# A change to a kernel

A Trainium2 kernel in raw Bass. Each change is traced through the code before it is run; then its result is given, and at the end why.

## The inputs

From the reference program:

~~~python
D_MODEL = 1024
BATCH = 1
SEQ = 512
DEPTH = 1
EPS = 1e-6
CHUNK = 128
SSD_INNER = D_MODEL
SSD_HEADDIM = 64
SSD_HEADS = SSD_INNER // SSD_HEADDIM
SSD_GROUPS = 2
SSD_STATE = 128
SSD_CONV = 4
SSD_CONV_DIM = SSD_INNER + 2 * SSD_GROUPS * SSD_STATE
LRU_WIDTH = D_MODEL
LRU_BLOCKS = 4
LRU_BLOCK = LRU_WIDTH // LRU_BLOCKS
LRU_CONV = 4
LRU_C = 8.0
RET_HEADS = 4
RET_QK_DIM = D_MODEL // (2 * RET_HEADS)
RET_V_DIM = D_MODEL // RET_HEADS
RET_WIDTH = RET_HEADS * RET_V_DIM
ROPE_BASE = 10000.0
FFN_DIM = 3 * D_MODEL
FFN_CONV = 3
N_BRANCHES = 3
IN_SPLITS = (SSD_INNER, SSD_CONV_DIM, SSD_HEADS, LRU_WIDTH, LRU_WIDTH,
             RET_HEADS * RET_QK_DIM, RET_HEADS * RET_QK_DIM, RET_WIDTH, RET_WIDTH,
             N_BRANCHES * D_MODEL)
IN_PROJ_DIM = sum(IN_SPLITS)
DEPTH_2 = 2
N_A_LAYERS = DEPTH_2 // 2
N_B_LAYERS = DEPTH_2 - N_A_LAYERS
D_FF = 2816
FFN_HALF = 0.5
MEM_TOKENS = 256
MEM_HEADS = 4
MEM_HEAD_DIM = 64
MEM_WIDTH = MEM_HEADS * MEM_HEAD_DIM
def setup_inputs(seed=0):
    out = dict(first_inputs(seed))
    for name, value in second_inputs(seed + 1).items():
        if name != "x":
            out[name + "_2"] = value
    return out
def setup_inputs(seed=0):
    import zlib
    import numpy as np
    out = dict(_drawn_inputs(seed))
    spreads = {}
    factors = {'ssd_conv_b': 2.708,
     'ssd_norm': 3.94,
     'lru_b_a': 8.0,
     'lru_b_i': 8.0,
     'norm_ffn': 2.726,
     'ffn_conv_b': 3.8,
     'mem_norm_g_2': 8.0,
     'g_mem_q_2': 8.0,
     'g_mem_k_2': 8.0,
     'g_q_lora_2': 8.0,
     'g_q_nope_2': 8.0,
     'g_q_rope_2': 8.0,
     'kv_norm_g_2': 8.0,
     'g_ckv_2': 8.0,
     'g_k_nope_2': 8.0,
     'g_k_rope_2': 8.0}
    for name, (base, spread) in spreads.items():
        noise = np.random.default_rng([zlib.crc32(name.encode()), seed]).standard_normal(out[name].shape)
        drawn = base * np.exp(spread * noise) if base else spread * noise
        out[name] = __import__('jax').numpy.asarray(drawn.astype(out[name].dtype))
    for name, factor in factors.items():
        out[name] = (out[name] * factor).astype(out[name].dtype)
    return out
~~~

## The kernel

This version passes the check below. Parts that the changes do not touch are left out, as marked.

~~~python
from contextlib import ExitStack
import numpy as np
import concourse.bass as bass
from concourse import mybir
F32 = mybir.dt.float32
F32R = mybir.dt.float32r
I32 = mybir.dt.int32
ALU = mybir.AluOpType
ACT = mybir.ActivationFunctionType
AX = mybir.AxisListType
P = 128
S = 512
D = 1024
DT = D // P
CH = S // P
EPS = 1e-6
KB = 8
RAW, HL = 4, 2
BANKS = 4
AUX = 4
SSD_HEADS, SSD_P, SSD_GROUPS = 16, 64, 2
XBC = 12
LRU_BLOCKS, LRU_C = 4, 8.0
RET_HEADS, RET_DK = 4, 128
# ... lines 25 to 47 left out
        self.n, self.t, self.s, self.panels, self.tiles, self.units = n, t, s, panels, tiles, units
def schedule():
    out, n, t, s = {}, 0, 0, 0
    for name, panels, tiles, units in STAGES:
# ... lines 52 to 54 left out
ST, PANELS = schedule()
# ... lines 56 to 60 left out
def split_count(n):
    return sum(split_by_pool(m) == split_by_pool(n) for m in range(n + 1))
# ... lines 63 to 77 left out
    for rooted, (name, tiles, dim, cols, by_scalar, slots) in enumerate(SMALL_NORMS):
        n = SmallNorm()
        n.tiles, n.dim, n.cols, n.by_scalar, n.heads = tiles, dim, cols, by_scalar, P // dim if dim < P else 1
# ... lines 81 to 113 left out
        self.heads, self.chunks, self.u0, self.t0, self.width, self.scale = heads, chunks, u0, t0, width, scale
# ... lines 115 to 130 left out
        self.sem, self.n, self.reg = sem, 0, None
# ... lines 132 to 141 left out
def build(nc, A, out):
    with ExitStack() as ctx:
        def sb(stack, name, shape, dt=F32):
            return stack.enter_context(nc.sbuf_tensor(name, shape, dt))
        def sem(name):
            return ctx.enter_context(nc.semaphore(name))
# ... lines 148 to 150 left out
        h_hi = sb(ctx, "h_hi", [P, DT, S], F32R)
        h_lo = sb(ctx, "h_lo", [P, DT, S], F32R)
        x = sb(ctx, "x", [P, DT, S])
        stage = sb(ctx, "stage", [P, 2, S])
        tmp = sb(ctx, "tmp", [P, 4, S])
# ... lines 156 to 163 left out
        with ExitStack() as one:
            with ExitStack() as r1:
                xb = sb(r1, "xb", [P, DT, S])
                xb_hi = sb(r1, "xb_hi", [P, DT, S], F32R)
                xb_lo = sb(r1, "xb_lo", [P, DT, S], F32R)
# ... lines 169 to 186 left out
            with ExitStack() as r2:
                br_hi = sb(r2, "br_hi", [P, DT, S], F32R)
                br_lo = sb(r2, "br_lo", [P, DT, S], F32R)
                with ExitStack() as r3:
                    sg = sb(r3, "sg", [P, DT, S])
# ... lines 192 to 241 left out
        ps = ctx.enter_context(nc.psum_tensor("ps", [P, 8, S], F32))
# ... lines 243 to 245 left out
        half_rate, neg_rate, half_bias = small[:, 0:8], small[:, 64:72], (small[:, 48:56], small[:, 56:64])
# ... lines 247 to 249 left out
        states = [[tmp[:, 0], tmp[:, 1]], [tmp[:, 2], tmp[:, 3]], [spare[:, 0], spare[:, 1]]]
        x_squares = [tmp[:, k] for k in range(4)] + [stage[:, k] for k in range(2)] + [acc[:], spare[:, 0]]
        by_token = lambda ap: ap.rearrange("p a (b n) -> p (a b) n", n=MEM)
        mem1_hi, mem1_lo = by_token(h_hi[:, 4:8]), by_token(h_lo[:, 4:8])
        mem_k1, mem_v1 = (spare[:, j].rearrange("p (a n) -> p a n", n=MEM) for j in range(2))
        mem_vt1 = rstd[:].rearrange("p (a n) -> p a n", n=MEM)
        cq_hi, cq_lo = h_hi[:, 0:3], h_lo[:, 0:3]
# ... lines 257 to 261 left out
            def __getitem__(self, at):
                return self.first[:, at[1]] if at[1] < H2 else self.last[:, at[1] - H2]
        gain_loaded = sem("gain_loaded")
# ... lines 265 to 270 stand in the diff
        x_again = [sem(f"x_again{k}") for k in range(DT)]
        side_loaded = sem("side_loaded")
        out_stored = sem("out_stored")
# ... lines 274 to 277 left out
        panel_done = sem("panel_done")
        drained = sem("drained")
        posted = sem("posted")
        conv_done = sem("conv_done")
        dve_step = sem("dve_step")
# ... lines 283 to 302 left out
        grown_done = sem("grown_done")
# ... lines 304 to 331 left out
        mem_att = [
            Attention(mem_sems, MEM_HEADS, 2, 0, 0, all_keys, MEM_D ** -0.5, True, probs, p_tok, (ps[:, 5], ps[:, 6]),
# ... lines 334 to 340 left out
        mla_first = Attention(mla_sems, BESIDE, 1, 0, 0, causal_keys, QK_DIM ** -0.5, False, probs, p_tok,
                              (ps[:, 5], ps[:, 6]), (ps[:, 7],), (ps[:, 4],), 1, 144, lambda t: (h_hi[:, t], h_lo[:, t]))
        mla_rest = Attention(mla_sems, MLA_HEADS - BESIDE, 1, BESIDE * CH, BESIDE, causal_keys, QK_DIM ** -0.5, False, probs,
                             p_tok, (ps[:, 5], ps[:, 6], ps[:, 2], ps[:, 3]), (ps[:, 7], ps[:, 1]),
                             (ps[:, 0], ps[:, 4]), 2, 144, lambda t: (h_hi[:, BESIDE + t], h_lo[:, BESIDE + t]))
        assert mla_first.n == mem_att[1].n
        UNITS = [(of_mla, u) for u in range(mla_first.n) for of_mla in (False, True)]
        TAIL = 7
        IDENT, ONES = mat["ident"], mat["ones"]
        eps_col = small[:, 160:161]
# ... lines 351 to 356 stand in the diff
        GATES = {"f1_in": 12, "s0a_in": 36, "s0b_in": 58, "s1a_in0": 80, "s1a_in": 84, "s1b_in": 102}
        EARLY = {"s0a_in": 3}
        def repeat(eng, name, group, body, steps=None, peel=False, cut=None):
            times = ST[name].tiles // group
            tail = int(ST[name].n + ST[name].panels == PANELS)
# ... lines 362 to 381 left out
        def lo_of(n):
            return lo_by_pool if split_by_pool(n) else lo_ready
        block = ctx.enter_context(nc.Block())
        @block.sync
        def _(sp):
# ... lines 387 to 397 left out
            def load(n, i=None):
                sp.wait_ge(lo_of(n), at(split_count(n), i, RAW))
                src = wst[n + RAW] if i is None else wst[bass.ds(i * RAW + (n + RAW), 1)].rearrange("a p n -> (a p) n")
                sp.dma_start(raw[:, n % RAW], src).then_inc(w_loaded[n % RAW], 16)
# ... lines 402 to 412 left out
        def _(pool):
# ... lines 414 to 426 left out
            pool.wait_ge(posted, ST["br0"].s + 8)
            pool.dma_start(rope_r[:], A["rope_r"]).then_inc(side_loaded, 16)
            pool.wait_ge(side_loaded, 16)
            pool.dma_start(tmp[:], A["ret_decay"]).then_inc(side_loaded, 16)
            pool.wait_ge(side_loaded, 32)
            split_run("retention")
            for c in range(DT):
                pool.wait_ge(posted, ST["br2"].s + c + 1)
                k = c // 2 + RET_HEADS * (c % 2)
                pool.dma_start(x_in[:, k], A["x"][:, k]).then_inc(x_again[k], 16)
            pool.wait_ge(posted, ST["s0a_out"].s + 8)
# ... lines 438 to 441 left out
            pool.wait_ge(posted, ST["s1a_out"].s + 8)
# ... lines 443 to 448 left out
            for t in range(DT):
                pool.wait_ge(posted, last.s + t + 1)
# ... lines 451 to 453 left out
        def _(pe):
# ... lines 455 to 457 left out
            late = [0]
            def three(dst, hi_w, lo_w, hi_x, lo_x, first, last):
                nc.tensor.matmul(dst, hi_w, hi_x, start=first, stop=False)
                nc.tensor.matmul(dst, hi_w, lo_x, start=False, stop=False)
                return nc.tensor.matmul(dst, lo_w, hi_x, start=False, stop=last)
            def blocks(n, k):
                sl = slice(k * P, (k + 1) * P)
                return w_hi[:, n % HL, sl], w_lo[:, n % HL, sl]
            def bank_free(t, i=None, step=0):
                if t >= BANKS:
                    pe.wait_ge(drained, at(t - BANKS + 1, i, step))
            def tile_part(n, t, hi, lo, part, parts, ktiles, i=None, nstep=0, tstep=0, ready=None, cols=S, more=None,
                          between=None):
                pe.wait_ge(lo_of(n), at(split_count(n), i, nstep))
                if part == 0:
                    bank_free(t, i, tstep)
                ks = range(part * KB, min(part * KB + KB, ktiles))
                for k in ks:
                    if between and k == between[0]:
                        between[1]()
                    if ready:
                        pe.wait_ge(ready[0], ready[1](k))
                    if more and more[1](k):
                        pe.wait_ge(more[0], more[1](k))
                    mm = three(bank(t)[:, 0:cols], *blocks(n, k - part * KB), hi[:, k], lo[:, k],
                               k == 0, k == ktiles - 1)
                mm.then_inc(panel_done, 1)
            def gemm(name, hi, lo, ready=None, ktiles=KB, groups=None, after_first=None, more=None,
                     between=None):
                st, parts = ST[name], -(-ktiles // KB)
                def body(i, o):
                    first = i is not None or o == 0
                    for b in range(4):
                        for part in range(parts):
                            start = first and b == 0
                            tile_part(st.n + (4 * o + b) * parts + part, st.t + 4 * o + b, hi, lo, part, parts, ktiles,
                                      i, 4 * parts, 4, ready if start else None, more=more if start else None,
                                      between=between if start else None)
                        if after_first and i is None and o == b == 0:
                            after_first()
                if groups is None:
                    repeat(pe, name, 4, body, peel=after_first is not None)
                for o in groups or ():
                    body(None, o)
            def h_tile(k):
                return hs[0] - DT + k + 1
            def norm_sum(ready, value, cols=S, tiles=DT):
# ... lines 505 to 507 left out
                nc.tensor.matmul(ps[:, AUX, 0:cols], ONES, acc[:, 0:cols], start=True, stop=True).then_inc(ss_done, 1)
                norms[0] += 1
                hs[0] += tiles
            def late_sum(two=False):
                late[0] += DT
                norm_sum(tile_squared, late[0], tiles=0)
                if two:
                    nc.tensor.matmul(ps[:, AUX + 1], ONES, spare[:, 0], start=True, stop=True).then_inc(ss_done, 1)
# ... lines 516 to 538 left out
            def spread_norms(*names):
                for name in names:
# ... lines 541 to 543 left out
                    for c in range(n.cols // P):
                        for head in range(n.heads):
                            rows = slice(P // n.heads * head, P // n.heads * (head + 1))
# ... lines 547 to 567 left out
            def att_start(a, score, tiles):
                pe.wait_ge(aux_used, aux[0])
                pe.wait_ge(rms_done, norms[0])
                pe.wait_ge(drained, tiles)
# ... lines 572 to 595 left out
            def first_sum():
                pe.wait_ge(ones_loaded, 16)
                pe.wait_ge(squares_summed, 1)
                nc.tensor.matmul(ps[:, AUX], ONES, x_squares[0], start=True, stop=True).then_inc(ss_done, 1)
                norms[0] += 1
                hs[0] += DT
            st = ST["lru_x"]
            for j in range(DT):
                tile_part(st.n + j, st.t + j, u_hi, u_lo, 0, 1, KB, ready=(u_ready, lambda k: k + 1) if j == 0 else None,
                          between=(4, first_sum) if j == 2 else None)
            gemm("gate1", h_hi, h_lo, (h_ready, h_tile))
            st, conv0 = ST["lru"], 0
            pe.wait_ge(const_loaded, 32)
            for b in range(LRU_BLOCKS):
                n, t = st.n + 3 * b, st.t + 6 * b
# ... lines 611 to 623 stand in the diff
                st = ST["br1"]
                for j in range(first, last):
                    tile_part(st.n + j, st.t + j, br_hi, br_lo, 0, 1, KB,
                              ready=(posted, lambda k: ST["lru"].s + k + 1) if j == 0 else None)
# ... lines 628 to 670 left out
            def spread(hd):
                if hd >= 2:
                    pe.wait_ge(grown_done, hd - 1)
                sel = ident_r[0:16, hd:hd + 1].to_broadcast([16, P])
                dst = ps[:, 4 + hd % 2]
                nc.tensor.matmul(dst, sel, acs_hi[:], start=True, stop=False)
                nc.tensor.matmul(dst, sel, acs_lo[:], start=False, stop=True).then_inc(bcast_done, 1)
            def y_diag(hd):
                t, rows, feats = y_tile(hd // 2), slice(SSD_P * (hd % 2), SSD_P * (hd % 2) + SSD_P), slice(SSD_P * hd, SSD_P * hd + SSD_P)
                if hd % 2 == 0:
                    bank_free(t)
                pe.wait_ge(m_ready, hd + 1)
                for c in range(CH):
                    mm = nc.tensor.matmul(bank(t)[rows, P * c:P * c + P], xs_tok[:, c, feats],
                                          decay[:, hd % 4, P * c:P * c + P], start=True, stop=True)
                mm.then_inc(y_done, 1)
            def chunk_state(g, c, b):
                k = (CH - 1) * g + c
                pe.wait_ge(weighed, g + 1)
                if k >= 2:
# ... lines 691 to 719 stand in the diff
                if p:
                    y_carried(p - 1)
            y_carried(DT - 1)
            gemm("z", h_hi, h_lo, groups=(0, 1))
            gemm("v", h_hi, h_lo, groups=[0])
            norm_sum(posted, ST["z"].s + 8)
            gemm("v", h_hi, h_lo, groups=[1])
            gemm("br0", br_hi, br_lo, (h_ready, h_tile))
            gemm("qk", h_hi, h_lo)
            for j in range(DT):
                tile_part(ST["g"].n + j, ST["g"].t + j, h_hi, h_lo, 0, 1, KB)
                dst = aux_tile()
                pe.wait_ge(drained, ST["qk"].t + j + 1)
                nc.tensor.matmul(dst, mat["pair_turn"], qk[:, j], start=True, stop=True).then_inc(aux_done, 1)
                dst = aux_tile()
                pe.wait_ge(drained, ST["v"].t + j + 1)
# ... lines 736 to 775 left out
            def memory_turned(drained_to, v_in):
                for j in range(2):
                    pe.wait_ge(drained, drained_to - 1 + j)
# ... lines 779 to 848 left out
            for g in range(3):
                n, t = st.n + g, st.t + 4 * g
                pe.wait_ge(lo_of(n), split_count(n))
# ... lines 852 to 856 left out
                mm.then_inc(panel_done, 1)
# ... lines 858 to 862 left out
            for hd in range(MLA_HEADS):
                t = ST["v_turned"].t + hd
                bank_free(t)
                pe.wait_ge(drained, ST["ukv"].t + 2 * hd + 2)
# ... lines 867 to 873 left out
            for g in range(5):
                n, t = st.n + g, st.t + 2 * g
                pe.wait_ge(lo_of(n), split_count(n))
# ... lines 877 to 880 left out
                mm.then_inc(panel_done, 1)
# ... lines 882 to 895 left out
            pe.wait_ge(drained, ST["wo1"].t)
# ... lines 897 to 928 left out
            gemm("wo1", h_hi, h_lo, (mla_rest.pv_taken, lambda k: min(max(k + 1, MLA_HEADS - 1), MLA_HEADS)),
                 more=(mem_att[1].pv_taken, lambda k: mem_att[1].t0 + k - MLA_HEADS + 1 if k >= MLA_HEADS else 0),
                 groups=(0, 1))
            ffn("s1b", new_x("wo1"), h=(h2_hi, h2_lo), mid=(Joined(mid_hi, h_hi), Joined(mid_lo, h_lo)))
        @block.scalar
        def _(act):
            norms, aux = [0], [0]
            def split(n, i=None, step=0):
                if n >= PANELS:
                    return
                r = n % RAW
                act.wait_ge(w_loaded[r], at(16 * (n // RAW + 1), i, 4 * step))
# ... lines 941 to 949 stand in the diff
                return stage[:, s % 2]
            def gemm(name, dst, func=ACT.Copy, parts=1, groups=None):
                st = ST[name]
                def body(i, o):
                    for b in range(4):
                        for part in range(parts):
                            n = st.n + (4 * o + b) * parts + part
                            split(n + 1, i, 4 * parts)
                        drain(n, st.t + 4 * o + b, dst(4 * o + b, i), i, 4 * parts, 4, func)
                if groups is None:
                    repeat(act, name, 4, body)
                for o in groups or ():
                    body(None, o)
            def to_stage(name):
                return lambda c, i: stage_slot(ST[name].s + c, i, 4)
            def to_pad(name):
                def room(c, i):
                    cv = CV[name] + c
                    if cv >= 2:
                        act.wait_ge(conv_done, at(cv - 1, i, 4))
# ... lines 970 to 976 left out
            def square(name, tile):
                n = NORM[name]
                nc.scalar.activation(tmp[:, n.slots[0], 0:n.cols], tile, ACT.Square).then_inc(act_squared, 1)
            def roots(*names):
                for name in names:
# ... lines 982 to 984 left out
                    nc.scalar.activation(small[:, n.stats], ps[:, AUX + (aux[0] - 1) % 4, 0:n.stats.stop - n.stats.start],
                                         ACT.Sqrt, bias=eps_col, scale=1.0 / n.dim).then_inc(small_rms, 1)
            def memory_root(r):
                aux[0] += 1
                act.wait_ge(aux_done, aux[0])
                nc.scalar.activation(r[:, 0:MEM], ps[:, AUX + (aux[0] - 1) % 4, 0:MEM], ACT.Sqrt, bias=eps_col,
                                     scale=1.0 / D).then_inc(mem_rms, 1)
            def att_copy(a, u):
                w, hd, q = a.width(u), u // a.per_head, P * a.chunks * (u % a.per_head)
                act.wait_ge(a.pt_done, a.u0 + u + 1)
                src = a.turned[u % len(a.turned)][:, 0:a.chunks * w]
                nc.scalar.activation(a.p_tok[:, hd % 2, 0:w // P, q:q + P * a.chunks],
                                     src.rearrange("p (c n) -> p c n", n=P * a.chunks), ACT.Copy).then_inc(a.pt_copied, 1)
            def att_unit(a, u):
# ... lines 999 to 1009 left out
                if u == a.n - 1:
                    for late in range(a.n - a.lag, a.n):
                        att_copy(a, late)
            split(0)
            for k in range(DT):
                act.wait_ge(x_loaded[k], 16)
                nc.scalar.activation(x_squares[k], x[:, k], ACT.Square).then_inc(act_squared, 1)
# ... lines 1017 to 1034 stand in the diff
            act.wait_ge(lam_ready, 1)
            for b in range(LRU_BLOCKS):
                n, t = st.n + 3 * b, st.t + 6 * b
                split(n + 2)
                for m in range(2):
                    j = 2 * b + m
# ... lines 1041 to 1047 stand in the diff
                    nc.scalar.activation(tmp[:, m], tmp[:, m], ACT.Tanh, bias=half_rate[:, j:j + 1],
                                         scale=half_rate[:, j:j + 1]).then_inc(lru_gate, 1)
                split(n + 3)
                for m in range(2):
# ... lines 1052 to 1058 stand in the diff
            pad_of = to_pad("xbc")
            def silu(c, i=None):
                act.wait_ge(conv_done, at(CV["xbc"] + c + 1, i, 4))
                tile = pick(xbc, c, i, 4)
                nc.scalar.activation(tile, tile, ACT.Silu).then_inc(act_done, 1)
            def xbc_body(i, o):
                for b in range(4):
                    c = 4 * o + b
                    split(st.n + c + 1, i, 4)
                    drain(st.n + c, st.t + c, pad_of(c, i), i, 4, 4)
                    if c >= 2:
                        silu(c - 2, i)
            repeat(act, "xbc", 4, xbc_body, peel=True)
            n, t = ST["dt"].n, ST["dt"].t
            split(n + 1)
# ... lines 1074 to 1082 stand in the diff
            act.wait_ge(aux_used, aux[0] - DT)
            nc.scalar.activation(tok[:, 2:4], tok[:, 2:4], ACT.Exp).then_inc(tail_done, 1)
            act.wait_ge(posted, ST["br1"].s + DT)
            def gate_out(j):
                drain(st.n + j, st.t + (j if j < 2 else 2 * j - 1), sg[:, j])
            def pair_out(p):
                dst = stage_slot(st.s + p)
                act.wait_ge(y_done, 2 * p + 2)
                nc.scalar.activation(dst, bank(st.t + (2 + 2 * p if p < DT - 2 else DT + p)), ACT.Copy).then_inc(drained, 1)
                if p + 2 < DT:
                    gate_out(p + 2)
# ... lines 1094 to 1096 left out
            for hd in range(SSD_HEADS):
# ... lines 1098 to 1100 left out
                for c in range(CH):
                    ins = nc.scalar.activation(decay[:, hd % 4, P * c:P * c + P], ps[:, 4 + hd % 2, P * c:P * c + P], ACT.Relu,
                                               bias=acs_tok[:, 16 * c + hd:16 * c + hd + 1], scale=-1.0)
                ins.then_inc(fall_ready, 1)
                act.wait_ge(fall_ready, hd + 1)
                nc.scalar.activation(decay[:, hd % 4], decay[:, hd % 4], ACT.Exp, scale=-1.0).then_inc(decay_done, 1)
                p, rows = hd // 2, slice(SSD_P * (hd % 2), SSD_P * (hd % 2) + SSD_P)
                if p >= 4:
                    act.wait_ge(posted, st.s + p - 3)
# ... lines 1110 to 1118 stand in the diff
                half = sg[:, 4 * o:4 * o + 4]
                if o == 0:
                    nc.scalar.activation(half, half, ACT.Sigmoid).then_inc(gate0_ready, 1)
                else:
                    root()
                gemm("v", lambda c, i: pick(sgl, c, i, 4), groups=[o])
                if o == 1:
                    nc.scalar.activation(half, half, ACT.Sigmoid).then_inc(gate0_ready, 1)
            gemm("br0", to_stage("br0"))
            gemm("qk", lambda c, i: pick(qk, c, i, 4))
            st = ST["g"]
            for j in range(DT):
# ... lines 1131 to 1133 left out
                drain(st.n + j, st.t + j, sgl[:, j], func=ACT.Silu)
            st = ST["ret_y"]
            for hd in range(RET_HEADS):
                split(st.n + 2 * hd + 1)
                for j in range(2):
# ... lines 1139 to 1141 left out
                    nc.scalar.activation(dst, bank(t), ACT.Copy).then_inc(drained, 1)
                for j in range(2):
                    k = 2 * hd + j
                    drain(st.n + k, st.t + 4 * hd + 2 + j, qk[:, hd + 4 * j], func=ACT.Sigmoid)
# ... lines 1146 to 1150 left out
            def gates(name, func, ready, first=None):
                st = ST[name]
                early = EARLY.get(name, 0)
                def body(i, o):
                    for pr in range(2):
# ... lines 1156 to 1162 left out
                        nc.scalar.activation(tmp[:, s % 2], tmp[:, s % 2], func).then_inc(act_done, 1)
                repeat(act, name, 4, body, peel=first is not None)
            gates("f1_in", ACT.Gelu_apprx_tanh,
                  lambda c, i: act.wait_ge(conv_done, at(CV["f1_in"] + c + 1, i, 2)), root)
            gemm("f1_out", to_stage("f1_out"), parts=3)
            def silus(name, first=None):
                gates(name, ACT.Silu, lambda c, i: act.wait_ge(drained, at(ST[name].t + 2 * c + 1, i, 4)), first)
# ... lines 1170 to 1185 left out
            def memory(l, k, v_in, behind=None):
                st = ST[f"mem{l}"]
                for j in range(4):
                    split(st.n + j + 1)
                    if j == 0:
                        act.wait_ge(drained, st.t)
                    drain(st.n + j, st.t + j, k[:, j] if j < 2 else v_in[:, j - 2], cols=MEM)
# ... lines 1193 to 1221 left out
            for g in range(3):
                split(st.n + g + 1)
                if g == 0:
                    act.wait_ge(drained, st.t)
                for m in range(4):
                    hd = 2 * g + m // 2
                    drain(st.n + g, st.t + 4 * g + m, (q_nope if m % 2 else k_nope)[:, hd])
# ... lines 1229 to 1245 left out
            act.wait_ge(drained, st.t - MLA_HEADS)
            squares_of(0)
            for hd in range(MLA_HEADS):
                act.wait_ge(v_turned, hd + 1)
                nc.scalar.activation(v_mla[:, :, P * hd:P * hd + P],
                                     bank(ST["v_turned"].t + hd).rearrange("p (c n) -> p c n", n=P), ACT.Copy)\
                    .then_inc(drained, 1)
            squares_of(1)
            for g in range(5):
                if g:
                    split(st.n + g + 1)
                for m in range(min(2, st.tiles - 2 * g)):
# ... lines 1258 to 1260 left out
                    drain(st.n + g, st.t + k, q_nope[:, k] if k < MLA_HEADS else q_rope[:, k - MLA_HEADS])
                roots_of(g)
                if g == 2:
                    act.wait_ge(drained, st.t + 6)
# ... lines 1265 to 1284 left out
        def _(dve):
# ... lines 1286 to 1288 left out
            def done(ins):
                steps.up(ins)
                dve.wait_ge(dve_step, steps.value())
            def split(n, i=None, step=0):
                if n >= PANELS or split_by_pool(n):
                    return
                dve.wait_ge(hi_ready, at(n + 1, i, step))
                v.tensor_tensor(w_lo[:, n % HL], raw[:, n % RAW], w_hi[:, n % HL].bitcast(F32), ALU.subtract)\
                    .then_inc(lo_ready, 1)
            def halves(hi, lo, src, sem=None):
                done(v.tensor_copy(hi, src))
                ins = v.tensor_tensor(lo, src, hi.bitcast(F32), ALU.subtract)
                if sem is None:
                    done(ins)
                else:
                    ins.then_inc(sem, 1)
# ... lines 1305 to 1320 left out
            def gemm(name, post, nsteps, parts=1, groups=None, before=None):
                st = ST[name]
                def body(i, o):
                    for b in range(4):
                        for part in range(parts):
                            split(st.n + (4 * o + b) * parts + part + 1, i, 4 * parts)
                        if post:
                            drained_tile(st.t + 4 * o + b, i, 4)
                            post(4 * o + b, i)
                        if before:
                            before(4 * o + b)
                if groups is None:
                    repeat(dve, name, 4, body, (steps, 4 * nsteps))
                for o in groups or ():
                    body(None, o)
# ... lines 1336 to 1349 left out
            def scaled(n, t, dst, i=None, step=0, scale=rstd[:]):
                dve.wait_ge(panel_done, at(n + 1, i, step))
                v.tensor_tensor(dst, bank(t), scale, ALU.mult).then_inc(drained, 1)
            def times_gain(hi, lo, src, gain, sem):
# ... lines 1354 to 1392 left out
            def squares(name, *tiles):
                n = NORM[name]
                for j, tile in enumerate(tiles):
                    v.tensor_tensor(tmp[:, n.slots[j], 0:n.cols], tile, tile, ALU.mult).then_inc(sq_ready, 1)
# ... lines 1397 to 1436 left out
            def residual(scale, name, gain, base=None, to=(h_hi, h_lo), old=None):
                st = ST[name]
                def post(c, i):
                    src = stage[:, (st.s + c) % 2]
# ... lines 1441 to 1447 left out
                    if gain is None:
                        ins.then_inc(posted, 1)
# ... lines 1450 to 1470 left out
            for k in range(1, DT):
                dve.wait_ge(act_squared, k + 1)
                ins = v.tensor_tensor(x_squares[0], x_squares[0], x_squares[k], ALU.add)
# ... lines 1474 to 1479 stand in the diff
            def lru_taps(c):
                src, dst = drained_to[c], xb[:, c]
                w = [vcol("lru_conv_w", 8 * k + c) for k in range(4)]
# ... lines 1483 to 1516 stand in the diff
            for g, name in enumerate(("lru_b_a", "lru_b_i")):
                v.tensor_scalar(half_bias[g], vec[:, VCOL[name]:VCOL[name] + 8], 0.5, None, ALU.mult)
            v.tensor_scalar(half_rate, neg, LRU_C / 4, None, ALU.mult)
            v.tensor_scalar(neg_rate, neg, -LRU_C / 2, None, ALU.mult).then_inc(lam_ready, 1)
            done(v.tensor_scalar(small[0:16, 9:10], small[0:16, 8:9], -1.0, None, ALU.mult))
            st, fall = ST["lru"], xb
# ... lines 1523 to 1563 left out
            def br1_tiles(first, last):
                st = ST["br1"]
                for c in range(first, last):
                    split(st.n + c + 1)
                    drained_tile(st.t + c)
                    v.tensor_tensor(x[:, c], sg[:, c], stage[:, (st.s + c) % 2], ALU.mult).then_inc(posted, 1)
# ... lines 1570 to 1573 left out
            for g in range(SSD_GROUPS):
                src = aux_tile()
                v.tensor_tensor(cb[:, g].rearrange("p (c n) -> p c n", n=P), src.rearrange("p (c n) -> p c n", n=P),
                                mat["upper"].unsqueeze(1).to_broadcast([P, CH, P]), ALU.mult).then_inc(aux_used, 1)
            for g in range(SSD_GROUPS):
                src = aux_tile()
                v.tensor_copy(b_tok[:, g], src[:, 0:(CH - 1) * P].rearrange("p (c n) -> p c n", n=P)).then_inc(aux_used, 1)
            src = aux_tile()
            done(v.tensor_copy(dt_tok, src[:, 0:64]))
            v.tensor_copy(acs_tok, src[:, 64:128]).then_inc(aux_used, 1)
            br1_tiles(3, 6)
            src = aux_tile()
            dve.wait_ge(aux_used, aux[0] - 1)
            done(v.tensor_copy(whole_chunk, src[:, 0:64]))
            v.tensor_tensor(tail, whole_chunk, acs_tok, ALU.subtract).then_inc(aux_used, 1)
            br1_tiles(6, 8)
            st = ST["ssd_y"]
            for j in range(DT):
                src = aux_tile()
# ... lines 1593 to 1606 left out
            def carry(g, c, b):
                dve.wait_ge(state_done, (CH - 1) * g + c + 1)
                if c == 0:
                    v.tensor_copy(states[0][g], ps[:, b]).then_inc(state_taken, 1)
                    return
                dve.wait_ge(state_taken, (CH - 1) * g + c)
                done(v.tensor_tensor(by_head(states[c][g]), by_head(states[c - 1][g]),
                                     per_head(whole_chunk[:, 16 * c + 8 * g:16 * c + 8 * g + 8]), ALU.mult))
                v.tensor_tensor(states[c][g], states[c][g], ps[:, b], ALU.add).then_inc(state_taken, 1)
            def pair_in(p):
# ... lines 1617 to 1623 stand in the diff
                v.tensor_tensor(y[:, P:S], y[:, P:S], late, ALU.add).then_inc(posted, 1)
            def masked(hd):
                dve.wait_ge(decay_done, hd + 1)
                v.tensor_tensor(decay[:, hd % 4], decay[:, hd % 4], cb[:, hd * SSD_GROUPS // SSD_HEADS], ALU.mult)\
# ... lines 1628 to 1630 left out
            carry(0, 0, 6)
            carry(0, 1, 7)
            masked(1)
            carry(0, 2, 6)
# ... lines 1635 to 1644 stand in the diff
            def gate_z(c, i):
                y = pick(xbc, c, i, 4)
                done(v.tensor_tensor(y, y, stage[:, (ST["z"].s + c) % 2], ALU.mult))
                square_sum(y, posted)
            def next_branch(name, split_out=False, gate=lambda c, i: pick(sg, c, i, 4)):
                def post(c, i):
                    part, m = tmp[:, 2 + c % 2], pick(x, c, i, 4)
                    done(v.tensor_tensor(part, gate(c, i), stage[:, (ST[name].s + c) % 2], ALU.mult))
                    ins = v.tensor_tensor(m, m, part, ALU.add)
# ... lines 1654 to 1656 left out
                    else:
                        ins.then_inc(posted, 1)
# ... lines 1659 to 1668 left out
            for j in range(DT):
                split(ST["g"].n + j + 1)
                turned = aux_tile()
                scale = 1.0 if j < RET_HEADS else RET_DK ** -0.5
# ... lines 1673 to 1675 left out
                v.tensor_tensor(q, q, turned, ALU.add).then_inc(aux_used, 1)
                src = aux_tile()
                v.tensor_copy(v_tok[:, :, P * j:P * j + P], src.rearrange("p (c n) -> p c n", n=P)).then_inc(aux_used, 1)
# ... lines 1679 to 1742 left out
            def unnormed(c, i):
# ... lines 1744 to 1749 left out
                v.tensor_tensor(spare[:, 0], spare[:, 0], z, ALU.add).then_inc(tile_squared, 1)
# ... lines 1751 to 1786 left out
            def memory_rms(r):
                aux[0] += 1
                dve.wait_ge(mem_rms, 1 if r is not rstd else 2)
# ... lines 1790 to 1797 left out
            def memory_values(v_by_token):
                for j in range(2):
                    src = aux_tile()
# ... lines 1801 to 2048 left out
    I = {k: np.asarray(a) for k, a in inputs.items()}
# ... lines 2050 to 2053 left out
        I[name] = np.concatenate([I[name].reshape(-1), np.zeros(P - SSD_HEADS, np.float32)])
    for name in ("g_mem_q_2", "g_mem_k_2", "g_q_rope_2", "g_k_rope_2"):
        I[name] = np.repeat(I[name].reshape(-1, 1, 64), 2, 1)
# ... lines 2057 to 2069 left out
~~~

## The check

Each version is built for the chip and then run in the instruction-level simulator with its race detector on. The run must end, and the outputs must be finite and agree with the reference within bounds. A version can fail by a data race, a semaphore race, a deadlock, NaN or inf, wrong values, a read of memory that it has not written, or a refusal by the build. The simulator fills memory that was never written with NaN and refuses most reads of bytes that still belong to an earlier tile.

## Change 1, to the kernel above

~~~diff
--- before.py
+++ after.py
@@ -265,6 +265,8 @@
         ones_loaded = sem("ones_loaded")
         const_loaded = sem("const_loaded")
         u_ready = sem("u_ready")
+        taps_done = sem("taps_done")
+        xb_cast = sem("xb_cast")
         squares_summed = sem("squares_summed")
         x_loaded = [sem(f"x_loaded{k}") for k in range(DT)]
         w_loaded = [sem(f"w_loaded{r}") for r in range(RAW)]
@@ -351,6 +353,8 @@
         whole = [(5, 0), (6, 0), (7, 0), (6, WIDTH[1])]
         def bank(t):
             return ps[:, t % BANKS]
+        def lru_bank(b, m):
+            return ps[:, AUX + m] if m < 4 else ps[:, (2 * b + m) % BANKS]
         def vcol(name, c, i=None, step=0):
             return col(vec, VCOL[name] + c, i, step)
         CV = {"lru_x": 0, "xbc": 8, "f1_in": 20}
@@ -611,13 +615,18 @@
                 pe.wait_ge(lo_of(n), split_count(n))
                 pe.wait_ge(conv_done, conv0 + 2 * b + 2)
                 for m in range(4):
-                    bank_free(t + m)
+                    if b:
+                        pe.wait_ge(drained, t + m - 5)
                     for k in range(2):
-                        mm = three(bank(t + m), *blocks(n, 2 * m + k), xb_hi[:, 2 * b + k], xb_lo[:, 2 * b + k],
+                        mm = three(lru_bank(b, m), *blocks(n, 2 * m + k), xb_hi[:, 2 * b + k], xb_lo[:, 2 * b + k],
                                    k == 0, k == 1)
                 mm.then_inc(panel_done, 1)
                 for j in range(2):
-                    tile_part(n + 1 + j, t + 4 + j, h_hi, h_lo, 0, 1, KB)
+                    pe.wait_ge(lo_of(n + 1 + j), split_count(n + 1 + j))
+                    pe.wait_ge(drained, t + j - 7 if b >= 2 else st.t)
+                    for k in range(KB):
+                        mm = three(lru_bank(b, 4 + j), *blocks(n + 1 + j, k), h_hi[:, k], h_lo[:, k], k == 0, k == KB - 1)
+                    mm.then_inc(panel_done, 1)
             gemm("xbc", h_hi, h_lo)
             tile_part(ST["dt"].n, ST["dt"].t, h_hi, h_lo, 0, 1, KB)
             def br1_tiles(first, last):
@@ -691,29 +700,35 @@
                     pe.wait_ge(state_taken, k - 1 if g == 0 else k)
                 nc.tensor.matmul(ps[:, b], b_tok[:, g, c], xw_tok[:, c, S * g:S * g + S], start=True, stop=True)\
                     .then_inc(state_done, 1)
+            def carried_bank(p):
+                return 6 + p % 2 if p >= 4 else 6
             def y_carried(p):
                 g = p // 4
                 pe.wait_ge(state_taken, (CH - 1) * (g + 1))
-                if p:
+                if p >= 4:
+                    pe.wait_ge(posted, st.s + p - 1)
+                elif p:
                     pe.wait_ge(posted, st.s + p)
                 for c in range(1, CH):
-                    mm = nc.tensor.matmul(ps[:, 6, P * c:P * c + P], states[c - 1][g][:, P * (p % 4):P * (p % 4) + P],
+                    mm = nc.tensor.matmul(ps[:, carried_bank(p), P * c:P * c + P], states[c - 1][g][:, P * (p % 4):P * (p % 4) + P],
                                           xbc[:, 10 + g, P * c:P * c + P], start=True, stop=True)
                 mm.then_inc(carried, 1)
             spread(0)
             spread(1)
             chunk_state(0, 0, 6)
             chunk_state(0, 1, 7)
+            spread(2)
+            spread(3)
             for p in range(DT):
-                if p + 1 < DT:
-                    spread(2 * p + 2)
+                if p + 2 < DT:
+                    spread(2 * p + 4)
                 y_diag(2 * p)
                 if p == 0:
                     chunk_state(0, 2, 6)
                 if p + 2 < DT:
                     gate_tile(p + 2)
-                if p + 1 < DT:
-                    spread(2 * p + 3)
+                if p + 2 < DT:
+                    spread(2 * p + 5)
                 y_diag(2 * p + 1)
                 if 1 <= p <= 3:
                     chunk_state(1, p - 1, 7)
@@ -941,9 +956,10 @@
                 if n >= HL:
                     act.wait_ge(panel_done, at(n - HL + 1, i, step))
                 nc.scalar.activation(w_hi[:, n % HL], raw[:, r], ACT.Copy).then_inc(hi_ready, 1)
-            def drain(n, t, dst, i=None, step=0, tstep=0, func=ACT.Copy, rows=slice(0, P), cols=S, bias=0.0, scale=1.0):
+            def drain(n, t, dst, i=None, step=0, tstep=0, func=ACT.Copy, rows=slice(0, P), cols=S, bias=0.0, scale=1.0, src=None):
                 act.wait_ge(panel_done, at(n + 1, i, step))
-                nc.scalar.activation(dst, bank(t)[rows, 0:cols], func, bias=bias, scale=scale).then_inc(drained, 1)
+                src = bank(t) if src is None else src
+                nc.scalar.activation(dst, src[rows, 0:cols], func, bias=bias, scale=scale).then_inc(drained, 1)
             def stage_slot(s, i=None, step=0):
                 if s >= 2:
                     act.wait_ge(posted, at(s - 1, i, step))
@@ -1017,18 +1033,23 @@
             split(1)
             split(2)
             act.wait_ge(consts_ready, 1)
+            split(3)
             root()
             nc.scalar.activation(small[0:16, 8:9], vcol("ssd_a_log", 0)[0:16], ACT.Exp).then_inc(sp_exp, 1)
             act.wait_ge(sp_in, 1)
             nc.scalar.activation(small[:, 24:32], small[:, 24:32], ACT.Exp).then_inc(sp_exp, 1)
-            for n in range(2, ST["lru_x"].panels):
-                split(n + 1)
+            for n in range(4, ST["lru_x"].panels + 1):
+                split(n)
             st = ST["gate1"]
             for j in range(DT):
                 split(st.n + j + 1)
-                if j == 0:
+                act.wait_ge(taps_done, j + 1)
+                nc.scalar.activation(xb_hi[:, j], xb[:, j], ACT.Copy).then_inc(xb_cast, 1)
+                if j == 1:
                     act.wait_ge(drained, st.t)
-                drain(st.n + j, st.t + j, sg[:, j], func=ACT.Sigmoid)
+                if j:
+                    drain(st.n + j - 1, st.t + j - 1, sg[:, j - 1], func=ACT.Sigmoid)
+            drain(st.n + DT - 1, st.t + DT - 1, sg[:, DT - 1], func=ACT.Sigmoid)
             st = ST["lru"]
             split(st.n + 1)
             act.wait_ge(conv_done, DT)
@@ -1041,7 +1062,8 @@
                     if b:
                         act.wait_ge(posted, st.s + 2 * b - 1 + m)
                     for g in range(2):
-                        drain(n, t + 2 * m + g, tmp[:, m + 2 * g], func=ACT.Tanh, bias=half_bias[g][:, j:j + 1], scale=0.5)
+                        drain(n, t + 2 * m + g, tmp[:, m + 2 * g], func=ACT.Tanh, bias=half_bias[g][:, j:j + 1], scale=0.5,
+                              src=lru_bank(b, 2 * m + g))
                     act.wait_ge(drained, t + 2 * m + 1)
                     nc.scalar.activation((acc, rstd)[m][:], tmp[:, m], ACT.Exp, bias=neg_rate[:, j:j + 1],
                                          scale=neg_rate[:, j:j + 1])
@@ -1052,7 +1074,8 @@
                     act.wait_ge(lru_gate, 4 * b + m + 1)
                     nc.scalar.activation(spare[:, m], tmp[:, m], ACT.Sqrt, scale=0.25).then_inc(lru_gate, 1)
                 for j in range(2):
-                    drain(n + 1 + j, t + 4 + j, stage_slot(st.s + 2 * b + j), func=ACT.Gelu_apprx_tanh)
+                    drain(n + 1 + j, t + 4 + j, stage_slot(st.s + 2 * b + j), func=ACT.Gelu_apprx_tanh,
+                          src=lru_bank(b, 4 + j))
                 if b + 1 < LRU_BLOCKS:
                     split(n + 4)
             st = ST["xbc"]
@@ -1074,9 +1097,14 @@
             silu(XBC - 2)
             silu(XBC - 1)
             drain(n, t, decay[0:16, 0], func=ACT.Identity, rows=slice(0, 16), bias=vcol("ssd_dt_bias", 0)[0:16])
+            split(n + 2)
             act.wait_ge(sp_in, 2)
             nc.scalar.activation(decay[0:16, 1], decay[0:16, 1], ACT.Exp).then_inc(sp_exp, 1)
-            gemm("br1", to_stage("br1"))
+            st = ST["br1"]
+            for j in range(DT):
+                if j:
+                    split(st.n + j + 1)
+                drain(st.n + j, st.t + j, stage_slot(st.s + j))
             st = ST["ssd_y"]
             aux[0] += 4 + 2 + DT
             split(st.n + 1)
@@ -1110,9 +1138,10 @@
                 nc.scalar.activation(grown[p % 4][rows, P:S], ps[rows, 4 + hd % 2, P:S], ACT.Exp).then_inc(grown_done, 1)
                 if hd % 2 and hd // 2 < DT - 2:
                     split(st.n + hd // 2 + 3)
-                elif hd % 2 == 0 and hd:
-                    pair_out(hd // 2 - 1)
-            pair_out(SSD_HEADS // 2 - 1)
+                elif hd % 2 == 0 and hd >= 4:
+                    pair_out(hd // 2 - 2)
+            pair_out(DT - 2)
+            pair_out(DT - 1)
             gemm("z", to_stage("z"), ACT.Silu)
             act.wait_ge(drained, st.t + st.tiles)
             for o in range(2):
@@ -1474,6 +1503,7 @@
                 if k < DT - 1:
                     done(ins)
             ins.then_inc(squares_summed, 1)
+            split(3)
             reciprocal_root()
             st = ST["lru_x"]
             drained_to = [acc[:], cpad[:, 0, 4:], cpad[:, 1, 4:], stage[:, 0], stage[:, 1], spare[:, 0], spare[:, 1], tmp[:, 0]]
@@ -1483,34 +1513,38 @@
                 done(v.tensor_scalar(dst, src, w[3], vcol("lru_conv_b", c), ALU.mult, ALU.add))
                 for back in range(1, 4):
                     later = dst[:, back:]
-                    done(v.scalar_tensor_tensor(out=later, in0=src[:, 0:S - back], scalar=w[3 - back], in1=later,
-                                                op0=ALU.mult, op1=ALU.add))
-            def lru_halves(c):
-                halves(xb_hi[:, c], xb_lo[:, c], xb[:, c], conv_done)
+                    ins = v.scalar_tensor_tensor(out=later, in0=src[:, 0:S - back], scalar=w[3 - back], in1=later,
+                                                 op0=ALU.mult, op1=ALU.add)
+                    if back < 3:
+                        done(ins)
+                ins.then_inc(taps_done, 1)
+            def lru_low(c):
+                dve.wait_ge(xb_cast, c + 1)
+                v.tensor_tensor(xb_lo[:, c], xb[:, c], xb_hi[:, c].bitcast(F32), ALU.subtract).then_inc(conv_done, 1)
             def mix_tile(k):
                 normalise(x, lambda k: vcol("norm_mix", k), h_hi, h_lo, (k,))
             for c in range(DT):
                 scaled(st.n + c, st.t + c, drained_to[c])
                 if c < 4:
                     mix_tile(2 * c)
-                elif c > 4:
-                    lru_halves(c - 5)
-                if c != 3:
-                    split(st.n + c + (3 if c < 3 else 2))
+                split(st.n + c + 4)
                 if c < 4:
                     mix_tile(2 * c + 1)
                 else:
                     dve.wait_ge(drained, st.t + c - 3)
                     lru_taps(c - 4)
+                    if c > 4:
+                        lru_low(c - 5)
             st = ST["gate1"]
-            for j in range(DT):
-                if j < 5:
-                    lru_halves(3 + j)
-                if j < DT - 1:
-                    split(st.n + j + 2)
+            for j in range(5):
                 if j < 4:
                     dve.wait_ge(drained, ST["lru_x"].t + 5 + j)
                     lru_taps(4 + j)
+                if j < 3:
+                    split(st.n + j + 4)
+                lru_low(3 + j)
+            for j in range(3, 5):
+                split(st.n + j + 4)
             dve.wait_ge(sp_exp, 2)
             log1p_twice(neg, z, w)
             done(v.scalar_tensor_tensor(out=neg, in0=lam, scalar=0.0, in1=neg, op0=ALU.max, op1=ALU.add))
@@ -1617,7 +1651,7 @@
                 y, late = xbc[:, p], grown[p % 4][:, P:S]
                 dve.wait_ge(carried, p + 1)
                 dve.wait_ge(grown_done, 2 * p + 2)
-                done(v.tensor_tensor(late, late, ps[:, 6, P:S], ALU.mult))
+                done(v.tensor_tensor(late, late, ps[:, 6 + p % 2 if p >= 4 else 6, P:S], ALU.mult))
                 drained_tile(st.t + (2 + 2 * p if p < DT - 2 else DT + p))
                 done(v.scalar_tensor_tensor(out=y, in0=y, scalar=vcol("ssd_d", p), in1=stage[:, (st.s + p) % 2],
                                             op0=ALU.mult, op1=ALU.add))
@@ -1635,10 +1669,11 @@
             weigh(1)
             for hd in range(2, SSD_HEADS):
                 masked(hd)
-                if hd % 2 == 0 and hd >= 4:
-                    if hd <= 8:
-                        carry(1, hd // 2 - 2, 7)
-                    pair_in(hd // 2 - 2)
+                if hd % 2 == 0 and 6 <= hd <= 10:
+                    carry(1, hd // 2 - 3, 7)
+                if hd % 2 == 0 and hd >= 6:
+                    pair_in(hd // 2 - 3)
+            pair_in(DT - 3)
             pair_in(DT - 2)
             pair_in(DT - 1)
             clear_acc()
~~~

### Trace

1. Inventory in diff order.
 - Semaphores `taps_done` and `xb_cast` are added.
 - `lru_bank(b, m)` gives banks 4..7 for m<4, else (2b+m)%4.
 - PE lru blocks use these banks with new `drained` waits.
 - `carried_bank(p)` is 6 for p<4, then 6+p%2, with a new `posted` wait.
 - `spread` runs two heads further ahead.
 - ACT `drain` takes `src`; `split(3)` moves before `root()`.
 - The `xb_hi` cast moves to ACT in gate1, whose drains lag by one.
 - lru drains read `lru_bank`. `split(n + 2)` moves up in dt, and br1 is unrolled.
 - `pair_out` lags by two pairs.
 - DVE: `split(3)` is early, `lru_taps` posts `taps_done`, `lru_low` is new, splits are renumbered, `pair_in` reads bank 6+p%2 from p=4, and `pair_in` and `carry` come one pair later.

2. Early splits. ACT does 0,1,2, then 3, then `range(4, 9)`, then gate1's 9..16. DVE does 3, then c+4 = 4..11, then 12,13,14 for j<3, then 15,16. No panel is skipped or doubled. Does `split(3)` before `root()` hang? It needs `panel_done` 2, from panels 0 and 1. `first_sum` sits inside tile 2, so neither panel depends on the root. Closed.

3. gate1 handshake. At c=5 DVE's `split(9)` needs ACT's j=0 split, which needs `panel_done` 8. Tile 7 needs `drained` 4, already given. ACT then waits for `taps_done` 1, made at c=4, and casts; `lru_low(0)` waits for `xb_cast` 1. At c=6, ACT j=1 splits 10 and casts before it waits for `drained` 8, so `lru_low(1)` is not stuck; c=7 gives the eighth drain. At the end, `lru_low(7)` needs ACT j=7. That needs `split(16)`, hence `panel_done` 15, hence lo(14), done at j=2. No cycle. The last tap op is ordered to ACT by `taps_done`, and back to DVE by `xb_cast`.

4. The cast is legal: `ACT.Copy` from fp32 into an F32R tile is what `w_hi` uses. `xb_hi` is written by ACT after `split(9)`, when all lru_x panels are done.

5. lru banks, with tiles from 16. Gate tile m of block b reuses bank 4+m of tile t-6+m, whose drain is count t+m-5. The wait is exactly `t + m - 5`. For b=0, bank 4 held the norm sum; `conv_done` follows `reciprocal_root`, hence the root's read. Gelu tiles: b=0 uses banks 0,1 and b=1 banks 2,3, both after `drained` 16. Block 2 needs tile 20 drained, count 21 = t-7 with t=28. Block 3 needs tile 26, count 27 = 34-7. Closed.

6. After lru, xbc tile 42 in bank 2 waits for `drained` 39, which covers tile 38; tile 43 waits for 40. Banks 4..7 of block 3 finish at count 38, which xbc's waits exceed before any later auxiliary tile. Closed.

7. dt and br1: `split(n + 2)` equals br1.n+1, and the loop then gives br1.n+2..br1.n+8, the same set as the old `gemm`. It waits for the dt panel, which the drain above it already awaited.

8. Deeper `spread`. `spread(4)` waits for `grown_done` 3, so banks 4 and 5 are safe. `spread(4)` now comes before `y_diag(0)`, so does ACT hd=4 overwrite decay slot 0 too early? The deciding ACT lines, 1098 to 1100, are left out; no finding rests here.

9. Progress at a middle trip, p=2. `spread(8)` needs grown 7 (ACT hd=6, whose broadcast came at p=1). `y_diag(4)` needs tile 2 drained, by `pair_out(0)` at hd=4. `chunk_state(1,1,7)` needs `state_taken` 4, from `carry(1,0,7)` at DVE hd=6. `y_carried(1)` needs `posted` st.s+1, from `pair_in(0)` at hd=6. Each source lies behind work already issued. p=3 and p=4 go the same way, so no deadlock shows.

10. Bank 6 in the carried part. Writers and readers:
 - `y_carried(3)` writes bank 6 and waits for `posted` st.s+3, that is `pair_in(2)`. Its reader is `pair_in(3)`, through `ps[:, 6 + p % 2 if p >= 4 else 6, P:S]` with p=3, so bank 6.
 - `y_carried(4)` has `carried_bank(4)` = 6+0 = 6, the same bank and columns. Its wait is `pe.wait_ge(posted, st.s + p - 1)` = st.s+3.
 Count st.s+3 covers pairs 0, 1 and 2 only. The bank is free when `pair_in(3)` has read it, which `posted` shows at st.s+4. The p-1 form assumes that the previous user of the bank is p-2, but at p=4 it is p-1.

11. Does another wait order them? `y_carried(4)` is issued at the end of PE p=5. `state_taken` 6 comes from `carry(1,2,7)` at DVE hd=10. `y_diag(11)` needs `m_ready` 12, from `masked(11)`. `spread(15)` needs grown 14, ACT hd=13 with p=6, waiting for `posted` st.s+3. `pair_out(4)` at ACT hd=12 takes its slot at `posted` st.s+3. `y_diag(10)` and `gate_tile(7)` need `drained` st.t+9 and st.t+10, from `pair_out(3)`. DVE runs `pair_in(3)` only at hd=12, after `masked(12)`. None of these requires it, so the DVE read of bank 6 and the PE write are unordered.

12. Remaining carried trips. p=5 takes bank 7, whose last state was taken at `state_taken` 6. p=6 takes bank 6 with `posted` st.s+5, covering `pair_in(4)`. p=7 takes bank 7 with st.s+6, covering `pair_in(5)`. Only p=4 is short. The Trainium skill, on PSUM, says that a TensorE write and a VectorE read of one bank and quadrant at once are an error which the chip does not arbitrate, and asks for semaphore guarding by bank.

13. Weighing. The splits, casts and lru banks close, and no cycle was found. The missing edge at p=4 exists on every schedule, and a race detector should report it before any comparison of values. If timing let `y_carried(4)` land first, pair 3 would also be wrong, but that comes later. The forecast is a data race on PSUM bank 6 between `y_carried(4)` and `pair_in(3)`.

Verdict before the run: it fails with a data race (chance of passing: 4 in 100).

### Result

The version failed with a data race.

~~~text
PsumBankConflict: PSUM bank conflict (core 0): PE WRITE(ps) and the earlier DVE READ(ps) both use PSUM bank 6, partitions 0-31, and nothing orders them: the earlier instruction is DVE instruction #380 and engine PE is only synchronized with DVE instructions through #378.
Prior Instruction I-14936 : DVE TensorTensor wait:S[grown_done]>=8 out=[dt.float32@cpad_set+648:[[1032, 128], [1, 384]]] in=[dt.float32@cpad_set+648:[[1032, 128], [1, 384]], dt.float32@ps_set+3200:[[4096, 128], [1, 384]]] op=AluOpType.mult  update:S[dve_step]++1
Current Instruction I-2386 :  PE Matmult wait:S[posted]>=19 out=[dt.float32@ps_set+3200:[[4096, 128], [1, 128]]] in=[dt.float32@xbc_set+5760:[[6144, 128], [1, 128]], dt.float32@tmp_set+512:[[2048, 128], [1, 128]]] start_tensor_calc=True stop_tensor_calc=True tile_size=(128, 128) tile_position=(0, 0) 
~~~

## Trying a fix

Step 10 found this: `posted`>=19 is PE's wait in `y_carried(4)`, making `st.s` 16. `grown_done`>=8 marks `pair_in(3)`, DVE #380's read of bank 6; PE knows DVE only through #378. Pair 4 needs `posted` 20; step 12 clears pairs 5 to 7.

~~~diff
--- before.py
+++ after.py
@@ -706,5 +706,5 @@
                 g = p // 4
                 pe.wait_ge(state_taken, (CH - 1) * (g + 1))
-                if p >= 4:
+                if p >= 5:
                     pe.wait_ge(posted, st.s + p - 1)
                 elif p:
~~~

Pair 4 now takes the `elif` and waits for `st.s + 4`, which follows `pair_in(3)`. The wait adds no visible cycle: `pair_in(3)` needs `masked(12)`, whose `spread(12)` is issued at p=4, and `y_carried(3)`, also from p=4; `y_carried(4)` comes at the end of p=5. Pairs 5 to 7 keep their alternating banks. The remaining risk is a fault hidden until now, such as decay slot reuse behind left-out lines; a pass is likely. Chance of passing: 90 in 100.

The patched version passed the check.

The pass confirms the missing edge, and no further fault showed in the check; the patched version was not run on a chip. The patch cures the fault with the order that the bank's reuse needs. It gives up only the relaxed wait at pair 4; pairs 5 to 7 keep the alternating banks. The decay slot doubt named in the forecast rests on left-out lines, and the run reported nothing there.

## Why change 1 failed

The Trainium skill on PSUM gives the rule: a TensorE write and a VectorE read of one bank and quadrant at once raise an error, and the read mostly returns wrong data. Before the change, `pe.wait_ge(posted, st.s + p)` covered every pair after the first, since one bank served them all. On a chip pair 3 could come out wrong when the two overlap, or when the write, which takes the same columns, lands before the read; this was not run.

The trace in hindsight. The forecast was right. Steps 10 and 11 decided it: one compared the count with the reader's own post, the other looked for a wait that orders the pair and found none. Step 8 rested on left-out ACT lines about the decay slots. The patched version keeps the deeper `spread` and passes, so the simulator found no fault there. It likewise keeps the lru banks, the ACT casts and the renumbered splits, which supports the closures of steps 2 to 7, and the alternation for p=5 to 7 that step 12 closed.

To carry over. When a single buffer, such as a PSUM bank, becomes an alternating pair part-way through a loop and the reuse wait is relaxed to match, list each buffer's previous user at the switch. The first trip there may still follow the immediately preceding one.
